# A change to a kernel

A Trainium2 kernel in raw Bass. Each change is traced through the code before it is run; then its result is given, and at the end why.

## The inputs

From the reference program:

~~~python
D_MODEL = 2048
BATCH = 1
SEQ = 256
DEPTH = 1
DEC_BATCH = 8
DEC_SEQ = 4
PAST_LEN = 2048
PAGE_SIZE = 128
BRANCH_W = D_MODEL // 2
N_BRANCH = 5
S5_GROUP = 16
S5_GROUPS = BRANCH_W // S5_GROUP
S5_STATE = 64
HG_HEADS = 8
HG_DK = BRANCH_W // HG_HEADS
HG_DV = BRANCH_W // HG_HEADS
GLA_HEADS = 4
GLA_KEY_W = BRANCH_W // 2
GLA_DK = GLA_KEY_W // GLA_HEADS
GLA_DV = BRANCH_W // GLA_HEADS
GLA_RANK = 16
GLA_GATE_TEMP = 16.0
LRU_BLOCKS = 8
LRU_BW = BRANCH_W // LRU_BLOCKS
CONV_W = 4
LRU_C = 8.0
N_MEM = 256
MEM_HEADS = 4
MEM_HD = BRANCH_W // MEM_HEADS
CHUNK = 64
EPS = 1e-6
IN_SPLITS = (
    ("a_x", BRANCH_W), ("a_g", BRANCH_W),
    ("b_q", BRANCH_W), ("b_f", BRANCH_W), ("b_i", BRANCH_W), ("b_g", BRANCH_W),
    ("c_q", GLA_KEY_W), ("c_k", GLA_KEY_W), ("c_v", BRANCH_W), ("c_r", GLA_RANK), ("c_g", BRANCH_W),
    ("d_x", BRANCH_W), ("d_g", BRANCH_W),
    ("e_q", BRANCH_W), ("e_g", BRANCH_W),
)
IN_WIDTH = sum(w for _, w in IN_SPLITS)
~~~

The reference program's inputs, by name, type and shape:

~~~text
x_prompt: float32 [1, 256, 2048]
x_sample: float32 [8, 4, 2048]
mem_prompt: float32 [1, 256, 2048]
state_s5_re: float32 [1, 8, 64, 64]
state_s5_im: float32 [1, 8, 64, 64]
state_hgrn: float32 [1, 8, 8, 128, 128]
state_gla: float32 [1, 8, 4, 128, 256]
state_rglru: float32 [1, 8, 1024]
state_conv: float32 [1, 8, 3, 1024]
cache_mem_k: float32 [1, 8, 256, 4, 256]
cache_mem_v: float32 [1, 8, 256, 4, 256]
norm_pre: float32 [1, 2048]
norm_post: float32 [1, 2048]
w_in: float32 [1, 2048, 13328]
s5_lam_re: float32 [1, 64, 64]
s5_lam_im: float32 [1, 64, 64]
s5_log_dt: float32 [1, 64]
s5_b_re: float32 [1, 64, 64, 16]
s5_b_im: float32 [1, 64, 64, 16]
s5_c_re: float32 [1, 64, 16, 64]
s5_c_im: float32 [1, 64, 16, 64]
s5_d: float32 [1, 1024]
s5_w_glu: float32 [1, 1024, 1024]
hg_lb_logits: float32 [1, 1024]
hg_norm: float32 [1, 128]
gla_w_up: float32 [1, 16, 512]
gla_b_up: float32 [1, 512]
gla_norm: float32 [1, 256]
conv_w: float32 [1, 4, 1024]
conv_b: float32 [1, 1024]
lru_w_r: float32 [1, 8, 128, 128]
lru_b_r: float32 [1, 1024]
lru_w_i: float32 [1, 8, 128, 128]
lru_b_i: float32 [1, 1024]
lru_lam: float32 [1, 1024]
mem_norm: float32 [1, 2048]
w_mem_k: float32 [1, 2048, 1024]
w_mem_v: float32 [1, 2048, 1024]
w_branch: float32 [1, 5, 1024, 2048]
w_merge: float32 [1, 2048, 10240]
w_out: float32 [1, 2048, 2048]
~~~

## The kernel

This version passes the check below. Parts that the changes do not touch are left out, as marked.

~~~python
from contextlib import ExitStack
import numpy as np
import concourse.bass as bass
from concourse import mybir
F32 = mybir.dt.float32
F32R = mybir.dt.float32r
ACT = mybir.ActivationFunctionType
ALU = mybir.AluOpType
AX = mybir.AxisListType
P = 128
D_MODEL = 2048
SEQ, NB, NT = 256, 8, 4
TS = NB * NT
T = SEQ + TS
KT = D_MODEL // P
W = D_MODEL // 2
WT = W // P
N_MEM = 256
HD = 256
EPS = 1e-6
CHUNK = 64
LRU_C = 8.0
GLA_RANK = 16
UK = 8
SLOTS = 4
BLK = 4
BLOCKS = SEQ // BLK
COLS = T // BLK
N_SEQ = 1 + NB
GATES = 4
HALVES = [64, 32, 16, 8, 4, 2, 1]
ROUND = 12582912.0
TWO_PI = (6.28125, 0.0019350051879882812, 3.0199159819567e-07)
PI_IN = 3.1415925
DIAG, CROSS, FINAL = 7, 7, 8
MERGES = "EDCBA"
# ... lines 37 to 61 left out
ORDER = stream()
ONE_UNIT = ("bE", "bD", "bC", "bB", "bA", "glu")
UNIT, END, TURN, PLACE = {}, {}, {}, {}
# ... lines 65 to 69 left out
N_UNITS = _u
class Chain:
    def __init__(self, eng, sem):
        self.eng, self.sem, self.k = eng, sem, 0
    def link(self, ins):
        ins.then_inc(self.sem, 1)
        self.k += 1
        self.eng.wait_ge(self.sem, self.k)
def build(nc, t):
    ctx = ExitStack()
    with ctx:
        def sb(name, shape, dt=F32, stack=ctx):
            return stack.enter_context(nc.sbuf_tensor(name, shape, dt))
        sems = {}
        def S(name):
            if name not in sems:
                sems[name] = ctx.enter_context(nc.semaphore(name))
            return sems[name]
# ... lines 88 to 108 left out
        gate_t = sb("gate_t", [P, GATES, T])
        a_last = sb("a_last", [P, 2, 32, N_SEQ])
        a_d = sb("a_d", [P, WT])
        a_inj = a_last[:, :, :, 1:N_SEQ]
        lev_mask = levels[:, 0:1024].rearrange("p (l t) -> p l t", t=P)
        kc = acc[:].rearrange("p k t -> p (k t)")[:, 0:2 * NB * N_MEM].rearrange(
            "p (d b m) -> p d b m", d=2, b=NB)
        kT = acc[:].rearrange("p k t -> p (k t)")[:, 2 * NB * N_MEM:].rearrange("p (d m) -> p d m", d=2)
        st = ExitStack()
        br0_hi, br0_lo = sb("br0_hi", [P, WT, T], F32R, st), sb("br0_lo", [P, WT, T], F32R, st)
        st.close()
        sq = sb("sq", [P, KT, T], F32, st)
        st.close()
        z_hi, z_lo = sb("z_hi", [P, WT, T], F32R, st), sb("z_lo", [P, WT, T], F32R, st)
        st.close()
        x_res = sb("x_res", [P, KT, T])
        br1_hi, br1_lo = sb("br1_hi", [P, WT, T], F32R, st), sb("br1_lo", [P, WT, T], F32R, st)
        st.close()
        vc = sb("vc", [P, 2, NB, HD], F32, st)
        vT = sb("vT", [P, 2, N_MEM], F32, st)
        st.close()
        mem = sb("mem", [P, KT, N_MEM], F32, st)
        st.close()
        sb("home1", [P, KT, T])
        e_st = ExitStack()
        m_hi = sb("m_hi", [P, KT, N_MEM], F32R, e_st)
        m_lo = sb("m_lo", [P, KT, N_MEM], F32R, e_st)
        eq = sb("eq", [P, 2, SEQ], F32, e_st)
        eq_own = sb("eq_own", [P, 2, NB, 32], F32, e_st)
        vm = sb("vm", [P, 2, HD], F32, e_st)
        prob = sb("prob", [P, 4, N_MEM], F32, e_st)
        mx = sb("mx", [P, 4], F32, e_st)
        rs = sb("rs", [P, 4], F32, e_st)
        e_gate = gate_t[:].rearrange("p (b v) t -> p b v t", b=2)
        e_th = half_out
        pT = prob[:, 0:2]
        pT_own = prob[:, 2:4].rearrange("p m (h c) -> p m h c", h=2)
        o_own = prob[:, 0:2]
        st_in = sb("st_in", [P, 3, 32], F32, e_st)
        st_cs = sb("st_cs", [P, 2, 32], F32, e_st)
        st_A = sb("st_A", [P, 2, 32], F32, e_st)
        st_z = sb("st_z", [P, 2, 32], F32, e_st)
        st_a, st_th, st_n, st_abs, st_mag, st_den = (
            sb(f"st_{n}", [P, 32], F32, e_st)[:] for n in ("a", "th", "n", "abs", "mag", "den"))
        st_t = sb("st_t", [P, 2, 256], F32, e_st)
        set_up = ExitStack()
        st_w = sb("st_w", [P, 2, 2, 8, 16], F32, set_up)
        st_wide = sb("st_wide", [P, 2, 8, 32], F32, set_up)
        set_up.close()
        st_tab = sb("st_tab", [P, 2, 8, BLOCKS], F32, set_up)
        set_up.close()
        e_st.close()
        st_dt = st_in[:, 2]
        n_st = ExitStack()
        sb("n_pad", [P, KT, N_MEM], F32R, n_st)
        sq_m = sb("sq_m", [P, KT, N_MEM], F32, n_st)
        n_st.close()
        d_st = ExitStack()
        d_cols = sb("d_cols", [P, 8, WT], F32, d_st)
        d_sp = sb("d_sp", [P, 8, WT], F32, d_st)
        d_cbuf = sb("d_cbuf", [P, WT, NB, 3], F32, d_st)
        d_h0 = sb("d_h0", [P, WT, NB], F32, d_st)
        d_w = sb("d_w", [P, WT, 2, P], F32, d_st)
        d_xp = sb("d_xp", [P, SEQ + 3], F32, d_st)
        d_xs = sb("d_xs", [P, NB, NT + 3], F32, d_st)
        xc = sb("xc", [P, T], F32, d_st)
        d_r = sb("d_r", [P, T], F32, d_st)
        d_i = sb("d_i", [P, T], F32, d_st)
        d_a = sb("d_a", [P, T], F32, d_st)
        d_L = sb("d_L", [P, T], F32, d_st)
        d_t = sb("d_t", [P, T], F32, d_st)
        d_u = sb("d_u", [P, T], F32, d_st)
        d_gate = sb("d_gate", [P, T], F32, d_st)
        d_th = sb("d_th", [P, T], F32, d_st)
        d_inj = sb("d_inj", [P, NB], F32, d_st)
        d_hlast = sb("d_hlast", [P, WT, N_SEQ], F32, d_st)
        d_clast = sb("d_clast", [P, WT, N_SEQ, 3], F32, d_st)
        d_hseq, d_out = d_t, d_i
        d_st.close()
        g_st = ExitStack()
        g_X = sb("g_X", [P, 9, T], F32, g_st)
        g_prod = sb("g_prod", [P, 8, P], F32, g_st)
        g_att = sb("g_att", [P, 3, P], F32, g_st)
        g_atts = sb("g_atts", [TS, TS], F32, g_st)
        g_q = sb("g_q", [P, T], F32, g_st)
        g_k = sb("g_k", [P, T], F32, g_st)
        g_g = sb("g_g", [P, T], F32, g_st)
        g_b = sb("g_b", [P, T], F32, g_st)
        g_kT = sb("g_kT", [P, 3, P], F32, g_st)
        g_t = sb("g_t", [P, 4, T], F32, g_st)
        g_eb = sb("g_eb", [P, NB], F32, g_st)
        g_bb = sb("g_bb", [P, 1], F32, g_st)
        g_cols = sb("g_cols", [P, 8], F32, g_st)
        g_lb = sb("g_lb", [P, 4, WT], F32, g_st)
        g_vm = g_prod[0:TS].rearrange("p l t -> p (l t)")
        v_st = ExitStack()
        def values(name, nv):
            return (sb(f"{name}_S0", [P, NB, nv * P], F32, v_st), sb(f"{name}_v", [P, nv, T], F32, v_st),
                    sb(f"{name}_vT", [P, 3, nv * P], F32, v_st), sb(f"{name}_e", [P, nv, T], F32, v_st),
                    sb(f"{name}_o", [P, nv, T], F32, v_st), sb(f"{name}_Sp", [P, nv * P], F32, v_st))
        c_values = values("c", 2)
        g_wu = sb("g_wu", [GLA_RANK, 4, P], F32, v_st)
        g_r = sb("g_r", [GLA_RANK, T], F32, v_st)
        v_st.close()
# ... lines 213 to 237 left out
        w_scratch = nc.dram_tensor("w_scratch", (WT, P, 9, 2, P), F32, kind="Internal").ap()
        tab_scratch = nc.dram_tensor("tab_scratch", (P, 3, 32, BLOCKS), F32, kind="Internal").ap()
        ps = ctx.enter_context(nc.psum_tensor("ps", [P, 8, 512], F32))
# ... lines 241 to 245 left out
        def bank(key):
            return TURN[key] % 2
        def out_of(key, n=T):
            return ps[:, bank(key), 0:n]
        def frees(key):
            return bank_free[bank(key)]
        def wait_block(eng, *key):
            eng.wait_ge(units_done, END[key] + 1)
        def wait_taken(eng, *key):
            eng.wait_ge(bank_free[bank(key)], TURN[key] // 2 + 1)
        def by_seq(ap):
            return ap[:, SEQ:T].rearrange("p (b t) -> p b t", t=NT)
        def home(m):
            return ((br0_hi, br0_lo), (br1_hi, br1_lo))[m % 2] if m < 4 else (br1_hi, br1_lo)
        def heads_before(i, nv):
            return (i, i * 2) if nv == 2 else (i + 4, i + 8)
        block = ctx.enter_context(nc.Block())
        @block.sync
        def _(sp):
# ... lines 265 to 267 left out
            for u in range(N_UNITS):
                slot = u % SLOTS
                if u >= SLOTS:
                    sp.wait_ge(lo_ready, u - SLOTS + 1)
                sp.dma_start(raw[:, slot], t["w"][u].rearrange("p (k c) -> p k c", k=UK)).then_inc(landed[slot], 16)
                if u == SLOTS - 1:
                    for half in range(2):
# ... lines 275 to 277 left out
        def _(pool):
            link = Chain(pool, S("pool_steps")).link
            def load(dst, src, name):
                pool.dma_start(dst, src).then_inc(S(name), 16)
            def tt(op, out, a, b):
                return pool.tensor_tensor(out, a, b, op)
            def ts(out, a, s1, s2, op0, op1=ALU.bypass):
                return pool.tensor_scalar(out, a, s1, s2, op0, op1)
# ... lines 286 to 312 left out
                    link(pool.affine_select(out=mask, in_=mask, compare_op=ALU.is_ge, fill=0.0, base=base,
                                            pattern=[[a * sign, b] for a, b in pattern], channel_multiplier=sign))
            link(pool.memset(eq_own[:], 0.0))
            ts(in_half[:, 1], in_half[:, 0], -1.0, None, ALU.mult).then_inc(S("masks_ready"), 1)
            load(st_in[:], t["a_state"], "a_params")
            load(a_d[:], t["a_d"], "a_params")
            pool.wait_ge(S("a_params"), 32)
            lr, li = st_in[:, 0], st_in[:, 1]
            link(tt(ALU.mult, st_den, lr, lr))
            link(tt(ALU.mult, st_n, li, li))
            tt(ALU.add, st_den, st_den, st_n).then_inc(S("a_square"), 1)
            pool.wait_ge(S("a_square"), 1)
            pool.wait_ge(S("a_dt"), 1)
            link(tt(ALU.mult, st_a, lr, st_dt))
            link(tt(ALU.mult, st_th, li, st_dt))
            link(ts(st_n, st_th, float(1 / (2 * np.pi)), ROUND, ALU.mult, ALU.add))
            link(ts(st_n, st_n, -ROUND, None, ALU.add))
            for part in TWO_PI:
                link(ts(st_abs, st_n, -part, None, ALU.mult))
                link(tt(ALU.add, st_th, st_th, st_abs))
            ts(st_th, st_th, -PI_IN, PI_IN, ALU.max, ALU.min).then_inc(S("a_theta"), 1)
            pool.wait_ge(S("a_trig"), 4)
            pool.wait_ge(S("a_inverse"), 1)
            link(tt(ALU.mult, st_A[:, 0], st_mag, st_cs[:, 0]))
            link(tt(ALU.mult, st_A[:, 1], st_mag, st_cs[:, 1]))
            link(ts(st_abs, st_A[:, 0], -1.0, None, ALU.add))
            for k, (x, y, op) in enumerate(((st_abs, st_A[:, 1], ALU.add), (st_A[:, 1], st_abs, ALU.subtract))):
                link(tt(ALU.mult, st_a, x, lr))
                link(tt(ALU.mult, st_n, y, li))
                link(tt(op, st_a, st_a, st_n))
                link(tt(ALU.mult, st_z[:, k], st_a, st_den))
            def times(dst, src, by, n):
                m = by.shape[2]
                c, s = (by[:, k].unsqueeze(1).unsqueeze(3).to_broadcast([P, 2, m, n]) for k in range(2))
                t1, t2 = (st_t[:, x, 0:2 * m * n].rearrange("p (k a b) -> p k a b", k=2, b=n) for x in range(2))
                tt(ALU.mult, t1, src, c)
                link(tt(ALU.mult, t2, src, s))
                tt(ALU.subtract, dst[:, 0], t1[:, 0], t2[:, 1])
                link(tt(ALU.add, dst[:, 1], t1[:, 1], t2[:, 0]))
            def squared(x):
                link(tt(ALU.mult, st_a, x[:, 0], x[:, 0]))
                link(tt(ALU.mult, st_n, x[:, 1], x[:, 1]))
                link(tt(ALU.mult, x[:, 1], x[:, 0], x[:, 1]))
                link(ts(x[:, 1], x[:, 1], 2.0, None, ALU.mult))
                link(tt(ALU.subtract, x[:, 0], st_a, st_n))
            def keep(q, n, src, minus):
                for k in range(2):
                    if q or n:
                        pool.wait_ge(S(f"w_kept{k}"), (9 * q + n) * 16)
                    wide = st_wide[:, k]
                    link(tt(ALU.mult, wide.rearrange("p s (h c) -> p s h c", h=2),
                            src[:, k].unsqueeze(2).to_broadcast([P, 8, 2, 16]),
                            in_half[:, k if minus else 0].unsqueeze(1).unsqueeze(3).to_broadcast([P, 8, 2, 16])))
                    load(w_scratch[2 * q:2 * q + 2, :, n, k].rearrange("i p c -> p i c"),
                         wide.rearrange("p (i a) c -> p i (a c)", i=2), f"w_kept{k}")
            for q in range(4):
                own = slice(8 * q, 8 * q + 8)
                load(st_w[:, 0], t["a_b"][:, :, own], "a_b_landed")
                pool.wait_ge(S("a_b_landed"), 32 * q + 16)
                times(st_w[:, 1], st_w[:, 0], st_z[:, :, own], 16)
                keep(q, 0, st_w[:, 1], False)
                for p in range(1, 4):
                    times(st_w[:, (p + 1) % 2], st_w[:, p % 2], st_A[:, :, own], 16)
                    keep(q, p, st_w[:, (p + 1) % 2], False)
                load(st_w[:, 1], t["a_c"][:, :, own], "a_b_landed")
                pool.wait_ge(S("a_b_landed"), 32 * q + 32)
                keep(q, 4, st_w[:, 1], True)
                for p in range(1, 5):
                    times(st_w[:, (p + 1) % 2], st_w[:, p % 2], st_A[:, :, own], 16)
                    keep(q, 4 + p, st_w[:, (p + 1) % 2], True)
            for _ in range(2):
                squared(st_A)
                squared(st_cs)
                link(tt(ALU.mult, st_mag, st_mag, st_mag))
            for n in range(2):
                pool.wait_ge(S(f"w_kept{n}"), 36 * 16)
            h0 = st_w[:, 0].rearrange("p k s c -> p (k s c)")[:, 0:128].rearrange("p (k s b) -> p k s b", k=2, b=NB)
            for q in range(4):
                own = slice(8 * q, 8 * q + 8)
                load(h0, t["a_h0"][:, :, own], "a_b_landed")
                pool.wait_ge(S("a_b_landed"), 128 + 16 * q + 16)
                times(a_inj[:, :, own], h0, st_A[:, :, own], NB)
            for q in range(4):
                own = slice(8 * q, 8 * q + 8)
                turn = st_z[:, :, own]
                link(tt(ALU.mult, turn, st_cs[:, :, own], ones[:, 0:16].rearrange("p (k s) -> p k s", k=2)))
                if q:
                    pool.wait_ge(S("tab_kept"), 32 * q)
                link(pool.memset(st_tab[:, 0, :, 0:1], 1.0))
                link(pool.memset(st_tab[:, 1, :, 0:1], 0.0))
                for m in (1, 2, 4, 8, 16, 32):
                    parts = 2 if m == 32 else 1
                    for part in range(parts):
                        half = slice(part * 8 // parts, (part + 1) * 8 // parts)
                        times(st_tab[:, 0:2, half, m:2 * m], st_tab[:, 0:2, half, 0:m], turn[:, :, half], m)
                    if m < 32:
                        a, n = st_a[:, 0:8], st_n[:, 0:8]
                        link(tt(ALU.mult, a, turn[:, 0], turn[:, 0]))
                        link(tt(ALU.mult, n, turn[:, 1], turn[:, 1]))
                        link(tt(ALU.mult, turn[:, 1], turn[:, 0], turn[:, 1]))
                        link(ts(turn[:, 1], turn[:, 1], 2.0, None, ALU.mult))
                        link(tt(ALU.subtract, turn[:, 0], a, n))
                load(tab_scratch[:, 0:2, own], st_tab[:], "tab_kept")
                decays = st_t[:].rearrange("p a (b q) -> p (a b) q", q=BLOCKS)
                link(tt(ALU.mult, decays, st_mag[:, own].unsqueeze(2).to_broadcast([P, 8, BLOCKS]),
                        starts[:, 0:BLOCKS].unsqueeze(1).to_broadcast([P, 8, BLOCKS])))
                load(tab_scratch[:, 2, own], decays, "tab_kept")
            pool.wait_ge(S("tab_kept"), 128)
            pool.wait_ge(S("d_lo"), WT)
            load(t["out_lru"], d_hlast[:], "d_stored")
            load(t["out_conv"], d_clast[:], "d_stored")
            pool.wait_ge(S("d_stored"), 32)
            S0, Sp = c_values[0], c_values[5]
            load(g_cols[:], t["g_cols"], "g_params")
            load(g_lb[:, 0], t["lb"], "g_params")
            load(g_wu[:], t["w_up"], "g_params")
            for i in range(4):
                if i:
                    pool.wait_ge(S("g_stored"), i * 32)
                load(S0[:], t["gla"][i], "g_S0_landed")
                pool.wait_ge(S("g_new"), i + 1)
                load(t["out_gla_s"][i], S0[:], "g_stored")
                pool.wait_ge(S("g_Sp"), i + 1)
                load(t["out_gla_p"][i], Sp[:], "g_stored")
            pool.wait_ge(S("g_stored"), 4 * 32)
            def weights_of(i):
                load(a_w[i % 2][:], w_scratch[i], f"a_w{i % 2}")
            def tables_of(i):
                load(a_tab[:, i % 2], tab_scratch[:, :, 4 * i:4 * i + 4], f"a_tab{i % 2}")
                load(a_h0[:, i % 2], t["a_h0"][:, :, 4 * i:4 * i + 4], f"a_tab{i % 2}")
            S0, Sp = h_values[0], h_values[5]
            pool.wait_ge(S("g_lo"), 8)
            weights_of(0)
            for i in range(8):
                if i:
                    pool.wait_ge(S("g_stored"), i * 32 + 4 * 32)
                load(S0[:], t["hgrn"][i], "g_S0_landed")
                pool.wait_ge(S("g_new"), i + 5)
                load(t["out_hg_s"][i], S0[:], "g_stored")
                pool.wait_ge(S("g_Sp"), i + 5)
                load(t["out_hg_p"][i], Sp[:], "g_stored")
            pool.wait_ge(S("g_stored"), 12 * 32)
            pool.wait_ge(S("g_lo"), 16)
            tables_of(0)
            pool.memset(a_H[:, :, :, :, 0:1], 0.0).then_inc(S("a_H_clear"), 1)
            weights_of(1)
            tables_of(1)
            for i in range(2, WT):
                pool.wait_ge(S("a_H_ready"), i - 1)
                pool.wait_ge(S("a_h0_placed"), i - 1)
                tables_of(i)
                pool.wait_ge(S("a_y_done"), i - 1)
                weights_of(i)
            pool.wait_ge(S("a_z_lo"), WT)
            load(t["out_s5"], a_last[:], "a_stored")
            wait_block(pool, "glu", WT - 1)
            load(x_res[:], t["x"], "res_landed")
            for q in range(4):
                ks = slice(q * KT // 4, (q + 1) * KT // 4)
                pool.wait_ge(S("y_ready"), q + 1)
                load(t["out_y"][:, ks], acc[:, ks], "y_stored")
            pool.wait_ge(S("a_stored"), 16)
            pool.wait_ge(S("y_stored"), 64)
        @block.scalar
        def _(act):
            state = {"u": 0}
            def f(out, in_, func, sem, **kw):
                act.activation(out, in_, func, **kw).then_inc(sem if not isinstance(sem, str) else S(sem), 1)
            def upto(last):
                for u in range(state["u"], min(last + 1, N_UNITS)):
                    slot = u % SLOTS
                    act.wait_ge(landed[slot], (u // SLOTS + 1) * 16)
                    if u >= SLOTS:
                        act.wait_ge(units_done, u - SLOTS + 1)
                    f(w_hi[:, slot], raw[:, slot], ACT.Copy, hi_ready)
                state["u"] = max(state["u"], last + 1)
            def gate(x, n):
                g = MERGES.index(x) * KT + n
                wait_block(act, "g" + x, n)
                if g >= GATES:
                    act.wait_ge(merge_done, g - GATES + 1)
                f(gate_t[:, g % GATES], out_of(("g" + x, n)), ACT.Tanh, frees(("g" + x, n)), scale=0.5)
            def load(dst, src, name):
                act.dma_start(dst, src).then_inc(S(name), 16)
            def ahead(*key):
                upto(END[ORDER[PLACE[key] + 2]])
            def query(n):
                ahead("eq", n)
                wait_block(act, "eq", n)
                if n >= 2:
                    act.wait_ge(S("e_scores"), n // 2 * 2)
                else:
                    act.wait_ge(S("masks_ready"), 1)
                src = ps[:, bank(("eq", n))]
                f(eq[:, n % 2], src[:, 0:SEQ], ACT.Copy, "e_q", scale=HD ** -0.5)
                f(eq_own[:, n % 2, :, 0:NT], by_seq(src), ACT.Copy, frees(("eq", n)), scale=HD ** -0.5)
            def half_gate(n):
                ahead("eg", n)
                wait_block(act, "eg", n)
                if n:
                    wait_taken(act, "eg", n - 1)
                f(e_th[:], out_of(("eg", n)), ACT.Tanh, "e_th", scale=0.5)
# ... lines 515 to 554 left out
            for i in range(4):
# ... lines 556 to 591 left out
                for v in range(2):
                    if i < 3:
                        query(2 * i + 2 + v)
                    else:
                        ahead("gE", v)
                        if v == 0:
                            act.wait_ge(S("e_lo"), 3)
                        gate("E", v)
                act.wait_ge(S("e_pt"), i + 1)
# ... lines 601 to 618 left out
            ahead("gE", 2)
            act.wait_ge(S("e_lo"), 4)
            gate("E", 2)
            act.wait_ge(S("d_abs_lam"), 1)
# ... lines 623 to 654 left out
            def heads_of(i, nv):
                n, v0 = heads_before(i, nv)
                def w(name, per=1, k=1):
                    act.wait_ge(S("g_" + name), n * per + k)
                def wv(name, k):
                    act.wait_ge(S("g_" + name), v0 + k)
                return w, wv
            def split_values(i, nv, vals):
                w, _ = heads_of(i, nv)
                w("vt")
                for tt in range(2):
                    f(vals[2][:, tt], ps[:, 2 + tt, 0:nv * P], ACT.Copy, "g_vT")
                f(vals[2][0:TS, 2], ps[0:TS, 4, 0:nv * P], ACT.Copy, "g_vT")
            def distances(i, nv):
                w, _ = heads_of(i, nv)
                w("D")
                f(g_X[:, 0:5, 0:SEQ], g_X[:, 0:5, 0:SEQ], ACT.Exp, "g_E")
                f(g_X[:, 5:9, :], g_X[:, 5:9, :], ACT.Exp, "g_E")
                f(g_eb[:], by_seq(g_b)[:, :, NT - 1], ACT.Exp, "g_E")
            def turned_keys(i, nv):
                w, _ = heads_of(i, nv)
                w("kt")
                f(g_kT[:, 0:2], ps[:, 5, 0:2 * P].rearrange("p (a b) -> p a b", a=2), ACT.Copy, "g_kT")
                f(g_kT[0:TS, 2], ps[0:TS, 5, 2 * P:3 * P], ACT.Copy, "g_kT")
                f(g_att[:, 1], ps[:, 6, 0:P], ACT.Copy, "g_cross_out")
            def squares(i, nv, vals):
                w, _ = heads_of(i, nv)
                w("o")
                for v in range(nv):
                    f(vals[4][:, v], ps[:, 2 + v, 0:T], ACT.Square, "g_sq")
                w("Sp_raw")
                if i or nv == 1:
                    w("stored", 32, 0)
                f(vals[5][:], ps[:, 4, 0:nv * P], ACT.Copy, "g_Sp")
            def inverse_root(i, nv):
                w, _ = heads_of(i, nv)
                w("ssq")
                f(g_t[:, 2], ps[:, 7, 0:T], ACT.Ln, "g_ln_ms", scale=1.0 / (nv * P), bias=eps[:])
                w("ln_ms")
                f(g_t[:, 3], g_t[:, 2], ACT.Exp, "g_rstd", scale=-0.5)
            def high_outputs(i, nv, vals, hi):
                _, wv = heads_of(i, nv)
                for v in range(nv):
                    wv("out", v + 1)
                    f(hi[:, i * nv + v:i * nv + v + 1, :], vals[4][:, v:v + 1], ACT.Copy, "g_hi")
            u0 = UNIT["cr", 0]
            upto(u0 + 2)
            act.wait_ge(S("g_params"), 48)
            wait_block(act, "cr", 0)
            act.wait_ge(S("tab_kept"), 128)
            f(g_r[:], ps[0:GLA_RANK, bank(("cr", 0)), 0:T], ACT.Copy, frees(("cr", 0)))
            act.wait_ge(S("lb_shift"), 1)
            f(g_lb[:, 2], g_lb[:, 1], ACT.Exp, "lb_exp")
            for i in range(4):
                vals = c_values
                u0 = UNIT["ck", i]
                upto(u0 + 3)
                act.wait_ge(S("c_z"), i + 1)
                if i:
                    act.wait_ge(S("g_rstd"), i)
                bias = g_cols[:, i + 4:i + 5]
                f(g_t[:, 0], ps[:, 7, 0:T], ACT.Abs, "c_abs", bias=bias)
                f(g_t[:, 2], ps[:, 7, 0:T], ACT.Identity, "c_zb", bias=bias)
# ... lines 718 to 801 left out
            def inputs_of(i):
                wait_block(act, "ax", i)
                if i >= 2:
                    act.wait_ge(S("a_y_done"), i - 1)
                f(a_ud[:, i % 2], out_of(("ax", i)), ACT.Copy, frees(("ax", i)))
            def weights_of(i):
                act.wait_ge(S("a_prep"), i + 1)
                for half in range(2):
                    f(a_B[:, 2 * half:2 * half + 2], ps[:, 4 + half].rearrange("p (n k s) -> p n k s", n=2, k=2), ACT.Copy, "a_B")
                act.wait_ge(S(f"a_tab{i % 2}"), 32 * (i // 2 + 1))
                f(a_H[:, i % 2, :, :, BLOCKS:COLS], a_h0[:, i % 2], ACT.Copy, "a_h0_placed")
            def outputs_of(i):
                act.wait_ge(S("a_y_done"), i + 1)
                if i:
                    act.wait_ge(S("a_z_lo"), i)
                f(a_y[:], ps[:, 6, 0:T], ACT.Copy, "a_y")
                f(a_gs[:], ps[:, 6, 0:T], ACT.Square, "a_y")
            def soft(i):
                act.wait_ge(S("a_inner"), i + 1)
                f(a_th, a_gs[:], ACT.Tanh, "a_tanh", scale=float(np.sqrt(2 / np.pi)))
            def high_inputs(i):
                act.wait_ge(S("a_z2"), i + 1)
                f(z_hi[:, i:i + 1, :], a_th.unsqueeze(1), ACT.Copy, "a_z_hi", scale=0.5)
# ... lines 825 to 888 left out
        def _(dve):
            link = Chain(dve, S("dve_steps")).link
            state = {"u": 0}
            def sg(ins, name):
                ins.then_inc(S(name) if isinstance(name, str) else name, 1)
            def mul(out, a, b):
                return dve.tensor_tensor(out, a, b, ALU.mult)
            def add(out, a, b):
                return dve.tensor_tensor(out, a, b, ALU.add)
            def sub(out, a, b):
                return dve.tensor_tensor(out, a, b, ALU.subtract)
            def ts(out, a, s1, s2, op0, op1=ALU.bypass):
                return dve.tensor_scalar(out, a, s1, s2, op0, op1)
            def stt(out, a, s, b, op0, op1):
                return dve.scalar_tensor_tensor(out=out, in0=a, scalar=s, in1=b, op0=op0, op1=op1)
            def upto(last):
                for u in range(state["u"], min(last + 1, N_UNITS)):
                    slot = u % SLOTS
                    dve.wait_ge(hi_ready, u + 1)
                    sg(sub(w_lo[:, slot], raw[:, slot], w_hi[:, slot].bitcast(F32)), lo_ready)
                state["u"] = max(state["u"], last + 1)
            def low(dst, src, scale, high):
                return stt(dst, src, scale, high.bitcast(F32), ALU.mult, ALU.subtract)
            def weigh(x, n):
                m = MERGES.index(x)
                g = m * KT + n
                wait_block(dve, "b" + x, n)
                wait_taken(dve, "g" + x, n)
                if g:
                    dve.wait_ge(merge_done, g)
                key = ("b" + x, n)
                sg(stt(half_out[:], gate_t[:, g % GATES], 1.0, out_of(key), ALU.add, ALU.mult), frees(key))
                wait_taken(dve, *key)
                dst, src = acc[:, n], half_out[:]
                if m == 0:
                    ins = ts(dst, src, 0.5, None, ALU.mult)
                else:
                    ins = stt(dst, src, 0.5, dst, ALU.mult, ALU.add)
                sg(ins, merge_done)
# ... lines 928 to 934 left out
            def normed(q):
                for k in range(4 * q, 4 * q + 4):
                    sg(stt(acc[:, k], acc[:, k], norm_cols[:, 0, k:k + 1], rstd[:], ALU.mult, ALU.mult), "normed")
            def split(q):
                ks = slice(q * 4, q * 4 + 4)
                dve.wait_ge(S("high"), q + 1)
                sg(sub(h_lo[:, ks], acc[:, ks], h_hi[:, ks].bitcast(F32)), "split")
# ... lines 942 to 958 left out
            def gated(n):
                key = ("eg", n)
                dve.wait_ge(S("e_th"), n + 1)
                if n >= 4:
                    dve.wait_ge(S("e_lo"), n // 2 - 1)
                sg(stt(e_gate[:, n // 2 % 2, n % 2], e_th[:], 1.0, out_of(key), ALU.add, ALU.mult), frees(key))
            for half in range(2):
# ... lines 966 to 975 left out
            for i in range(4):
# ... lines 977 to 1004 left out
                dve.wait_ge(S("e_out"), i + 1)
                sg(low(br0_lo[:, 2 * i:2 * i + 2, :], e_gate[:, i % 2], 0.5, br0_hi[:, 2 * i:2 * i + 2, :]), "e_lo")
            dve.wait_ge(S("d_params"), 64)
            lam = d_cols[:, 7]
# ... lines 1009 to 1081 left out
            def silu(nth, key, e):
                dve.wait_ge(S("g_ge"), nth)
                link(ts(e, e, 1.0, None, ALU.add))
                link(dve.reciprocal(e, e))
                sg(mul(e, e, out_of(key)), frees(key))
            def halves(ap, h):
                n = T if 2 * h <= NT else SEQ
                return ap[:, 0:n].rearrange("p (b two h) -> p b two h", two=2, h=h), n // (2 * h)
            def heads_of(i, nv):
                n, v0 = heads_before(i, nv)
                def w(name, per=1, k=1):
                    dve.wait_ge(S("g_" + name), n * per + k)
                def wv(name, k):
                    dve.wait_ge(S("g_" + name), v0 + k)
                return w, wv
            def level_distances(ls):
                for l in ls:
                    h = HALVES[l]
                    (bv, n), (xv, _) = halves(g_b, h), halves(g_X[:, l], h)
                    mid = bv[:, :, 0, h - 1:h].to_broadcast([P, n, h])
                    if h == CHUNK:
                        dve.tensor_copy(xv[:, :, 1], bv[:, :, 1])
                    else:
                        sub(xv[:, :, 1], bv[:, :, 1], mid)
                    ins = sub(xv[:, :, 0], mid, bv[:, :, 0])
                link(ins)
# ... lines 1108 to 1122 left out
            def keys_and_queries(ls):
                for l in ls:
                    h = HALVES[l]
                    (xv, _), (qv, _), (kv, _) = halves(g_X[:, l], h), halves(g_q, h), halves(g_k, h)
                    mul(xv[:, :, 1], xv[:, :, 1], qv[:, :, 1])
                    ins = mul(xv[:, :, 0], xv[:, :, 0], kv[:, :, 0])
                return ins
            def end_keys_and_queries():
                cross, final = g_X[:, CROSS], g_X[:, FINAL]
                mul(cross[:, 0:P], cross[:, 0:P], g_k[:, 0:P])
                mul(cross[:, P:T], cross[:, P:T], g_q[:, P:T])
                sg(mul(final, final, g_k[:]), "g_X")
            def attention(i, nv, n):
                w, _ = heads_of(i, nv)
                w("levels", 3, 1 + 2 * n)
                link(mul(g_prod[:].rearrange("p l t -> p (l t)"), ps[:, 2:4].rearrange("p a t -> p (a t)"),
                         levels[:, 0:1024]))
                sg(dve.tensor_reduce(g_att[:, 2 * n], g_prod[:].rearrange("p l t -> p t l"), AX.X, ALU.add), "g_att")
                w("att", 3, 1 + 2 * n)
                if n == 0:
                    w("levels", 3, 2)
                    own = g_prod[0:TS, 0:3, 0:TS]
                    link(mul(own, ps[0:TS, 4, 0:3 * TS].rearrange("p (l t) -> p l t", t=TS), lev_mask[0:TS, 5:8, 0:TS]))
                    sg(dve.tensor_reduce(g_atts[:], own.rearrange("p l t -> p t l"), AX.X, ALU.add), "g_att")
                    w("att", 3, 2)
            def own_values(i, nv, vals, half):
                w, wv = heads_of(i, nv)
                n = NB // nv
                if half:
                    wv("up", half)
                else:
                    w("vT", 3, 3)
                sg(mul(g_vm.rearrange("p (b v) -> p b v", v=nv * P),
                       vals[2][0:TS, 2].unsqueeze(1).to_broadcast([TS, n, nv * P]),
                       in_seq[:, half * n:(half + 1) * n].unsqueeze(2).to_broadcast([TS, n, nv * P])), "g_vm")
            def new_states(i, nv, vals, half):
                w, wv = heads_of(i, nv)
                n = NB // nv
                wv("up", half + 1)
                if half == 0:
                    w("o")
                for b in range(n):
                    s = vals[0][:, half * n + b]
                    ins = stt(s, s, g_eb[:, half * n + b:half * n + b + 1], up[:, b * nv * P:(b + 1) * nv * P],
                              ALU.mult, ALU.add)
                sg(ins, "g_new" if half == nv - 1 else "g_half_new")
            def outputs(i, nv, vals):
                w, _ = heads_of(i, nv)
                w("rstd")
                for v in range(nv):
                    link(mul(vals[4][:, v], ps[:, 2 + v, 0:T], g_t[:, 3]))
                    gain = g_cols[:, v:v + 1] if nv == 2 else g_cols[:, 2:3]
                    sg(stt(vals[4][:, v], vals[4][:, v], gain, vals[3][:, v], ALU.mult, ALU.mult), "g_out")
            def low_outputs(i, nv, vals, hi, lo):
                _, wv = heads_of(i, nv)
                for v in range(nv):
                    wv("out", v + 1)
                    wv("hi", v + 1)
                    br = slice(i * nv + v, i * nv + v + 1)
                    sg(low(lo[:, br, :], vals[4][:, v:v + 1], 1.0, hi[:, br, :]), "g_lo")
            weigh("E", 15)
            dve.wait_ge(S("g_params"), 48)
            sg(sub(g_lb[:, 1], g_lb[:, 0], g_lb[:, 0]), "lb_shift")
            upto(UNIT["cr", 0] + 3)
            dve.wait_ge(S("lb_exp"), 1)
            link(dve.reciprocal(g_lb[:, 3], g_lb[:, 2]))
            link(mul(g_lb[:, 3], g_lb[:, 3], g_lb[:, 2]))
            link(sub(g_lb[:, 0], g_lb[:, 3], g_lb[:, 3]))
            link(ts(g_lb[:, 1], g_lb[:, 0], -1.0, 1.0, ALU.mult, ALU.add))
            for i in range(4):
                vals = c_values
                u0 = UNIT["ck", i]
                if i:
                    weigh("D", 4 * i - 1)
                upto(u0 + 3)
                dve.wait_ge(S("c_l1"), i + 1)
                link(stt(g_g[:], g_t[:, 2], 0.0, g_t[:, 3], ALU.min, ALU.subtract))
                link(ts(g_g[:], g_g[:], 1.0 / 16.0, None, ALU.mult))
                link(dve.tensor_tensor_scan(g_b[:], chunks[:], g_g[:], 0.0, ALU.mult, ALU.add))
                upto(u0 + 4)
                level_distances((0, 1, 2, 3))
                upto(u0 + 5)
                level_distances((4, 5, 6))
                end_distances()
                upto(u0 + 9)
                w, _ = heads_of(i, 2)
                w("E", 3, 3)
                wait_taken(dve, "cq", i)
                keys_and_queries((0, 1, 2, 3))
                upto(u0 + 10)
                keys_and_queries((4, 5, 6))
                end_keys_and_queries()
                upto(u0 + 13)
                attention(i, 2, 0)
                upto(u0 + 14)
                silu(2 * i + 1, ("cg", 2 * i), vals[3][:, 0])
                upto(u0 + 15)
                attention(i, 2, 1)
                own_values(i, 2, vals, 0)
                upto(u0 + 16)
                silu(2 * i + 2, ("cg", 2 * i + 1), vals[3][:, 1])
                upto(u0 + 17)
                new_states(i, 2, vals, 0)
                own_values(i, 2, vals, 1)
                upto(u0 + 18)
                weigh("D", 4 * i)
                new_states(i, 2, vals, 1)
                outputs(i, 2, vals)
                upto(u0 + 20)
# ... lines 1232 to 1236 left out
            for i in range(8):
# ... lines 1238 to 1252 left out
                sg(ts(g_t[:, 0], g_g[:], -1.0, 40.0, ALU.mult, ALU.min), "b_kz")
                bound, rest = g_lb[:, 0, i:i + 1], g_lb[:, 1, i:i + 1]
                dve.wait_ge(S("b_em"), i + 1)
                sg(ts(g_t[:, 1], g_t[:, 1], bound, rest, ALU.mult, ALU.add), "b_mixed")
# ... lines 1257 to 1283 left out
            def taps(i):
                dve.wait_ge(S("a_prep"), i + 1)
                raw_taps = ps[:, 7].rearrange("p (n g c) -> p n g c", n=4, g=8)
                link(mul(a_K[:].rearrange("p n (g c) -> p n g c", g=8), raw_taps,
                         in_group[:].unsqueeze(1).unsqueeze(3).to_broadcast([P, 4, 8, 16])))
                sg(stt(a_K[:, 0], ident[:], a_d[:, i:i + 1], a_K[:, 0], ALU.mult, ALU.add), "a_K")
# ... lines 1290 to 1319 left out
            def inner(i):
                dve.wait_ge(S("a_y"), 2 * i + 2)
                link(ts(a_gs[:], a_gs[:], 0.044715, 1.0, ALU.mult, ALU.add))
                sg(mul(a_gs[:], a_gs[:], a_y[:]), "a_inner")
            def soft(i):
                dve.wait_ge(S("a_tanh"), i + 1)
                sg(stt(a_th, a_th, 1.0, a_y[:], ALU.add, ALU.mult), "a_z2")
                dve.wait_ge(S("a_z2"), i + 1)
                link(mul(zg[:, i:i + 1, :], a_th.unsqueeze(1), a_gate[:].unsqueeze(1)))
                dve.wait_ge(S("a_z_hi"), i + 1)
                sg(low(z_lo[:, i:i + 1, :], a_th.unsqueeze(1), 0.5, z_hi[:, i:i + 1, :]), "a_z_lo")
# ... lines 1331 to 1385 left out
        def _(pe):
            def mm(out, a, b, start=True, stop=True):
                return pe.matmul(out, a, b, start=start, stop=stop)
            def sg(ins, name):
                ins.then_inc(S(name) if isinstance(name, str) else name, 1)
            def project(key, x_hi, x_lo, n=T, wait_x=()):
# ... lines 1392 to 1395 left out
                for u in range(n_units):
                    slot = (UNIT[key] + u) % SLOTS
                    pe.wait_ge(lo_ready, UNIT[key] + u + 1)
                    for k in range(UK):
# ... lines 1400 to 1402 left out
                        first, last = kt == 0, kt == n_units * UK - 1
                        mm(out, w_hi[:, slot, k], x_hi[:, kt], first, False)
                        mm(out, w_lo[:, slot, k], x_hi[:, kt], False, False)
                        ins = mm(out, w_hi[:, slot, k], x_lo[:, kt], False, last)
                    sg(ins, units_done)
            def h(name, n):
                project((name, n), h_hi, h_lo)
            def gate(x, n):
                h("g" + x, n)
            def branch(x, n):
                project(("b" + x, n), *home(MERGES.index(x)))
# ... lines 1414 to 1489 left out
            for i in range(WT):
# ... lines 1491 to 1506 left out
                else:
                    pe.wait_ge(S("e_lo"), 4)
                    branch("E", 0)
                branch("E", 2 * i + 1)
            def heads_of(i, nv):
                n, v0 = heads_before(i, nv)
                def w(name, per=1, k=1):
                    pe.wait_ge(S("g_" + name), n * per + k)
                def wv(name, k):
                    pe.wait_ge(S("g_" + name), v0 + k)
                return w, wv
            def turn_values(i, nv, vals, key):
                w, wv = heads_of(i, nv)
                wait_taken(pe, *key)
                if i or nv == 1:
                    wv("out", 0)
                    w("new", 1, 0)
                    w("Sp", 1, 0)
                for v in range(nv):
                    for tt in range(2):
                        pe.transpose(ps[:, 2 + tt, v * P:(v + 1) * P], vals[1][:, v, tt * P:(tt + 1) * P], ident[:])
                    ins = pe.transpose(ps[0:TS, 4, v * P:(v + 1) * P], vals[1][:, v, SEQ:T], ident[:])
                sg(ins, "g_vt")
            lev = ps[:, 2:4].rearrange("p a (l t) -> p (a l) t", t=P)
            def pairs(tok):
                for l in range(7):
                    mm(lev[:, l], g_X[:, l, tok], g_X[:, l, tok])
                sg(mm(lev[:, DIAG], g_k[:, tok], g_q[:, tok]), "g_levels")
            def first_pairs(i, nv):
                w, _ = heads_of(i, nv)
                w("X")
                w("vT", 3, 3)
                pairs(slice(0, P))
                for n, (a, b) in enumerate(((g_X[:, 5], g_X[:, 5]), (g_X[:, 6], g_X[:, 6]), (g_k, g_q))):
                    ins = mm(ps[0:TS, 4, n * TS:(n + 1) * TS], a[:, SEQ:T], b[:, SEQ:T])
                sg(ins, "g_levels")
                mm(ps[:, 6, 0:P], g_X[:, CROSS, 0:P], g_X[:, CROSS, P:2 * P])
                for tt in range(2):
                    pe.transpose(ps[:, 5, tt * P:(tt + 1) * P], g_X[:, FINAL, tt * P:(tt + 1) * P], ident[:])
                sg(pe.transpose(ps[0:TS, 5, 2 * P:3 * P], g_X[:, FINAL, SEQ:T], ident[:]), "g_kt")
            def second_pairs(i, nv):
                w, _ = heads_of(i, nv)
                w("att", 3, 1)
                pairs(slice(P, 2 * P))
            def mixed(i, nv, vals):
# ... lines 1552 to 1554 left out
                w("cross_out")
                pe.wait_ge(S("g_S0_landed"), n * 16 + 16)
                for v in range(nv):
                    out, val = ps[:, 2 + v], lambda m: vals[2][:, m, v * P:(v + 1) * P]
# ... lines 1559 to 1568 left out
            def updates(i, nv, half):
                w, wv = heads_of(i, nv)
                wv("vm", half + 1)
                if half:
                    pe.wait_ge(S("g_half_new"), i + 1)
                mm(ps[:, 5], g_kT[0:TS, 2], g_vm[:, 0:512])
                sg(mm(ps[:, 6], g_kT[0:TS, 2], g_vm[:, 512:1024]), "g_up")
            def sum_squares(i, nv, vals):
                _, wv = heads_of(i, nv)
                wv("sq", nv)
                for v in range(nv):
                    ins = mm(ps[:, 7, 0:T], ones[:], vals[4][:, v], v == 0, v == nv - 1)
                sg(ins, "g_ssq")
            h("cr", 0)
            for i in range(4):
                if i == 0:
                    pe.wait_ge(S("g_params"), 48)
                    wait_taken(pe, "cr", 0)
                else:
                    w, _ = heads_of(i, 2)
                    w("rstd", 1, 0)
                sg(mm(ps[:, 7, 0:T], g_wu[:, i], g_r[:]), "c_z")
                h("ck", i)
                h("cq", i)
                h("cv", 2 * i)
                h("cv", 2 * i + 1)
                turn_values(i, 2, c_values, ("cv", 2 * i + 1))
                gate("D", 4 * i)
                first_pairs(i, 2)
                h("cg", 2 * i)
                second_pairs(i, 2)
                h("cg", 2 * i + 1)
                mixed(i, 2, c_values)
                updates(i, 2, 0)
                if i == 0:
                    pe.wait_ge(S("d_lo"), WT)
                branch("D", 4 * i)
                sum_squares(i, 2, c_values)
                updates(i, 2, 1)
                gate("D", 4 * i + 1)
# ... lines 1609 to 1646 left out
            def by_block(ap):
                return ap.rearrange("p (q j) -> p q j", j=BLK)
            def inputs(i):
                wait_taken(pe, "ax", i)
                pe.wait_ge(S("a_B"), 2 * i + 2)
                u = by_block(a_ud[:, i % 2])
                for k in range(2):
                    for n in range(4):
                        for pair in range(4):
                            rows = slice(32 * pair, 32 * pair + 32)
                            ins = mm(ps[:, 2 + pair, k * COLS:(k + 1) * COLS], a_B[rows, n, k], u[rows, :, BLK - 1 - n],
                                     n + k == 0, n + k == BLK)
                sg(ins, "a_S")
# ... lines 1660 to 1710 left out
SPLITS = (("a_x", W), ("a_g", W), ("b_q", W), ("b_f", W), ("b_i", W), ("b_g", W), ("c_q", W // 2), ("c_k", W // 2),
          ("c_v", W), ("c_r", GLA_RANK), ("c_g", W), ("d_x", W), ("d_g", W), ("e_q", W), ("e_g", W))
NAMES = {"eq": "e_q", "eg": "e_g", "dx": "d_x", "dg": "d_g", "cq": "c_q", "ck": "c_k", "cv": "c_v", "cg": "c_g",
         "hf": "b_f", "hq": "b_q", "hi": "b_i", "hg": "b_g", "ax": "a_x", "ag": "a_g"}
def blocks(w):
    rows, cols = w.shape
    return w.reshape(rows // (UK * P), UK, P, cols // P, P).transpose(3, 0, 2, 1, 4).reshape(cols // P, -1, P, UK * P)
def tiles(a):
    a = a.reshape(*a.shape[:-1], -1, P)
    return np.moveaxis(np.moveaxis(a, -1, 0), -1, 1)
def layout(x):
# ... lines 1722 to 1730 left out
    wb.update(ek=blocks(g["w_mem_k"]), ev=blocks(g["w_mem_v"]), cr=blocks(low_rank), glu=blocks(g["s5_w_glu"]),
              out=blocks(g["w_out"]))
# ... lines 1733 to 1737 left out
    def cache(a):
        return a.reshape(NB, N_MEM, 4, HD).transpose(2, 0, 1, 3)
# ... lines 1740 to 1745 left out
    out = {
# ... lines 1747 to 1752 left out
        "d_w": np.stack([g["lru_w_r"], g["lru_w_i"]], 2).transpose(1, 0, 2, 3),
        "g_cols": np.concatenate([tiles(g["gla_norm"]), tiles(g["hg_norm"]), tiles(g["hg_norm"]), tiles(g["gla_b_up"])], 1),
        "lb": tiles(g["hg_lb_logits"]),
        "w_up": g["gla_w_up"].reshape(GLA_RANK, 4, P),
        "gla": g["state_gla"].transpose(1, 2, 0, 3), "hgrn": g["state_hgrn"].transpose(1, 2, 0, 3),
        "a_state": np.stack([states(flat(g["s5_lam_re"])), states(flat(g["s5_lam_im"])),
                             states(np.repeat(g["s5_log_dt"], 64))], 1),
# ... lines 1760 to 1764 left out
OUTPUTS = {"out_y": (P, KT, T), "out_mem_k": (4, P, 2, N_MEM), "out_mem_v": (4, P, 2, N_MEM),
# ... lines 1766 to 1768 left out
def kernel(**inputs):
# ... lines 1770 to 1773 left out
    t = {name: nc.dram_tensor(f"in_{name}", a.shape, F32, kind="ExternalInput").ap() for name, a in arrays.items()}
    t.update({name: nc.dram_tensor(name, shape, F32, kind="ExternalOutput").ap() for name, shape in OUTPUTS.items()})
# ... lines 1776 to 1791 left out
~~~

## The check

Each version is built for the chip and then run in the instruction-level simulator with its race detector on. The run must end, and the outputs must be finite and agree with the reference within bounds. A version can fail by a data race, a semaphore race, a deadlock, NaN or inf, wrong values, a read of memory that it has not written, or a refusal by the build. The simulator fills memory that was never written with NaN and refuses most reads of bytes that still belong to an earlier tile.

## Change 1, to the kernel above

~~~diff
--- before.py
+++ after.py
@@ -153,7 +153,7 @@
         st_t = sb("st_t", [P, 2, 256], F32, e_st)
         set_up = ExitStack()
         st_w = sb("st_w", [P, 2, 2, 8, 16], F32, set_up)
-        st_wide = sb("st_wide", [P, 2, 8, 32], F32, set_up)
+        st_wide = sb("st_wide", [P, 3, 8, 32], F32, set_up)
         set_up.close()
         st_tab = sb("st_tab", [P, 2, 8, BLOCKS], F32, set_up)
         set_up.close()
@@ -357,14 +357,15 @@
                 link(tt(ALU.subtract, x[:, 0], st_a, st_n))
             def keep(q, n, src, minus):
                 for k in range(2):
-                    if q or n:
-                        pool.wait_ge(S(f"w_kept{k}"), (9 * q + n) * 16)
-                    wide = st_wide[:, k]
+                    turn, slot = divmod(2 * (9 * q + n) + k, 3)
+                    if turn:
+                        pool.wait_ge(S(f"w_kept{slot}"), turn * 16)
+                    wide = st_wide[:, slot]
                     link(tt(ALU.mult, wide.rearrange("p s (h c) -> p s h c", h=2),
                             src[:, k].unsqueeze(2).to_broadcast([P, 8, 2, 16]),
                             in_half[:, k if minus else 0].unsqueeze(1).unsqueeze(3).to_broadcast([P, 8, 2, 16])))
                     load(w_scratch[2 * q:2 * q + 2, :, n, k].rearrange("i p c -> p i c"),
-                         wide.rearrange("p (i a) c -> p i (a c)", i=2), f"w_kept{k}")
+                         wide.rearrange("p (i a) c -> p i (a c)", i=2), f"w_kept{slot}")
             for q in range(4):
                 own = slice(8 * q, 8 * q + 8)
                 load(st_w[:, 0], t["a_b"][:, :, own], "a_b_landed")
@@ -384,8 +385,8 @@
                 squared(st_A)
                 squared(st_cs)
                 link(tt(ALU.mult, st_mag, st_mag, st_mag))
-            for n in range(2):
-                pool.wait_ge(S(f"w_kept{n}"), 36 * 16)
+            for n in range(3):
+                pool.wait_ge(S(f"w_kept{n}"), 24 * 16)
             h0 = st_w[:, 0].rearrange("p k s c -> p (k s c)")[:, 0:128].rearrange("p (k s b) -> p k s b", k=2, b=NB)
             for q in range(4):
                 own = slice(8 * q, 8 * q + 8)
@@ -418,18 +419,20 @@
                         starts[:, 0:BLOCKS].unsqueeze(1).to_broadcast([P, 8, BLOCKS])))
                 load(tab_scratch[:, 2, own], decays, "tab_kept")
             pool.wait_ge(S("tab_kept"), 128)
+            pool.wait_ge(S("e_lo"), 4)
+            S0, Sp = c_values[0], c_values[5]
+            load(g_cols[:], t["g_cols"], "g_params")
+            load(g_lb[:, 0], t["lb"], "g_params")
+            load(g_wu[:], t["w_up"], "g_params")
+            load(S0[:], t["gla"][0], "g_S0_landed")
             pool.wait_ge(S("d_lo"), WT)
             load(t["out_lru"], d_hlast[:], "d_stored")
             load(t["out_conv"], d_clast[:], "d_stored")
             pool.wait_ge(S("d_stored"), 32)
-            S0, Sp = c_values[0], c_values[5]
-            load(g_cols[:], t["g_cols"], "g_params")
-            load(g_lb[:, 0], t["lb"], "g_params")
-            load(g_wu[:], t["w_up"], "g_params")
             for i in range(4):
                 if i:
                     pool.wait_ge(S("g_stored"), i * 32)
-                load(S0[:], t["gla"][i], "g_S0_landed")
+                    load(S0[:], t["gla"][i], "g_S0_landed")
                 pool.wait_ge(S("g_new"), i + 1)
                 load(t["out_gla_s"][i], S0[:], "g_stored")
                 pool.wait_ge(S("g_Sp"), i + 1)
@@ -1181,6 +1184,7 @@
                     br = slice(i * nv + v, i * nv + v + 1)
                     sg(low(lo[:, br, :], vals[4][:, v:v + 1], 1.0, hi[:, br, :]), "g_lo")
             weigh("E", 15)
+            dve.wait_ge(S("d_stored"), 32)
             dve.wait_ge(S("g_params"), 48)
             sg(sub(g_lb[:, 1], g_lb[:, 0], g_lb[:, 0]), "lb_shift")
             upto(UNIT["cr", 0] + 3)
~~~

### Trace

1. The hunks in order.
- `st_wide` goes from 2 to 3 slots, 2048 to 3072 bytes per partition, in `set_up`.
- `keep` numbers its 72 stores and uses slot = number mod 3, with semaphores `w_kept0..2`.
- The final wait becomes 3 semaphores at 24*16.
- On the pool queue, the loads of `g_cols`, `g_lb[:, 0]`, `g_wu` and the first `c_S0` move above `d_lo`, behind `e_lo >= 4`. The S0 load in the loop is kept only for i > 0.
- DVE gains `wait_ge(S("d_stored"), 32)` before its `g_params` wait.

2. Slot arithmetic. q=0,n=0 gives numbers 0 and 1: turn 0, slots 0 and 1, no wait. n=1 gives 2 (turn 0, slot 2) and 3 (turn 1, slot 0, waits `w_kept0` >= 16). A middle trip, q=2,n=0, gives 36 (turn 12, slot 0, waits 192) and 37 (slot 1, waits 192). The last, q=3,n=8, gives 70 (turn 23, slot 1) and 71 (turn 23, slot 2), both waiting 368. Before turn t exactly t stores were issued on that slot, so 16*t is the full total and no later store can fill it in. The Trainium skill's DMA page warns that two DMAs in flight on one semaphore make a partial count meaningless; here at most one is in flight per semaphore.

3. Final wait: 72/3 = 24 stores per slot, 24*16 = 384 on each of three semaphores. All `w_scratch` writes have landed before `weights_of(0)` reads them on the same queue. `w_kept2` is created by `S` at first use. No printed line waits for 36*16 any more.

4. Does the third slot touch other data? Offsets from the base of `e_st`, in bytes, alignment padding left out: `m_hi` 0, `m_lo` 16384, `eq` 32768, `eq_own` 34816, `vm` 36864, `prob` 38912, `mx`/`rs` 43008, `st_in` 43040, `st_cs` 43424, `st_A` 43680, `st_z` 43936, six columns from 44192, `st_t` 44960, `st_w` 47008, `st_wide` 49056 to 52128. `st_tab` reuses 47008 to 51104. It is first written after the three final waits, so the stores from `st_wide` have finished. The new 1024 bytes lie past every other e-phase buffer.

5. Space. The e region was 51104 and is now 52128, alignment padding left out. Persistent large tensors: `acc`, `x_res`, `home1` at 18432 each, `h_hi`/`h_lo` about 36864, `raw`/`w_hi`/`w_lo` about 49152, `gate_t` 4608: 145920. `levels`, `ident`, `ones`, `chunks`, `starts`, `rstd`, `half_out`, `a_last` and small ones add roughly 14 KB. That gives about 212 KB against about 212992 usable. The declarations in the cut lines 88 to 108 and the a-phase ones are not printed, so the sum is not exact; it points to a fit, with little room.

6. Do the early loads land on live d-phase buffers? `d_st`, alignment padding left out: `d_cols` 0, `d_sp` 256, `d_cbuf` 512, `d_h0` 1280, `d_w` 1536, `d_xp` 9728, `d_xs` 10764, then nine rows of 1152 from 10988 to 21356, `d_inj`, `d_hlast` 21388, `d_clast` 21676 to 22540. `g_st`, likewise: `g_X` 0, `g_prod` 10368, `g_att` 14464, `g_atts` 16000, `g_q` 16128, `g_k`, `g_g`, `g_b` to 20736, `g_kT` to 22272, `g_t` to 26880, `g_eb`, `g_bb` to 26916, `g_cols` to 26948, `g_lb` to 27076. Then `c_S0` to 35268, `c_v` 37572, `c_vT` 40644, `c_e` 42948, `c_o` 45252, `c_Sp` 46276, `g_wu` 48324, `g_r` 49476. All four loaded tensors start above 26900, over 4 KB past `d_clast`. Alignment padding cannot close that gap. The suspicion closes on these offsets.

7. Do they land on live e-phase buffers? `g_cols`, `g_lb` and most of `c_S0` cover `m_lo`; the rest of `c_S0` covers `eq` and the start of `eq_own`. `e_lo` reaches 4 after `dve.wait_ge(S("e_out"), i + 1)` with i=3, the last head's output. The PE reads of `eq`, `eq_own` and the memory operands feed scores, probabilities and that output, so they precede it. The middle lines of the E loops are left out. `g_wu` (46276 to 48324) covers the tail of `st_t` and the start of `st_tab`; their stores are covered by `pool.wait_ge(S("tab_kept"), 128)`, 4 trips of 32, just above.

8. Which orders did the old `g_params` carry? It implied `d_lo >= 8` and `d_stored`; now it does not. `d_hlast`/`d_clast` lie under `g_kT` and `g_t`, and d buffers lie under `g_X`. DVE: the added wait for 32, the full total of two stores, precedes every g-phase write. ACT: after `g_params` it writes `g_r` (47172+1152 = 48324 upward), clear of d and guarded by its own `tab_kept` wait. Next it waits `lb_shift`, which DVE raises only after `d_stored`. Its writes of `g_lb[:, 2]`, then `g_t[:, 0]`, come later. ACT is therefore closed.

9. PE writes no SBUF, but `mm(ps[:, 7, 0:T], g_wu[:, i], g_r[:])` writes bank 7. Could a d-phase read of that bank still be open? PE first runs `h("cr", 0)` and `wait_taken(pe, "cr", 0)`. The bank is freed by ACT's `g_r` copy, which sits after all ACT's d-phase work in its FIFO queue. For DVE, the `cr` units need `lo_ready`. The printed `upto(UNIT["cr", 0] + 3)` stands after `d_stored`, though an earlier cut line may cover some of these units. `cr` also reuses a bank that earlier blocks freed, one of them, `bE` 14, through DVE's late weighing. The D lines are cut, so this rests on the printed order; nothing printed shows an open reader.

10. First state load. `g_S0_landed` gets 16 early, then one per i from 1 to 3, total 64 as before; the hgrn loop continues from there. PE's `n * 16 + 16` keeps its meaning. For i>0 the load follows `g_stored >= 32*i`, so S0 is stored before it is overwritten. For i=0 nothing else writes `c_S0` between its load and `new_states`.

11. Deadlock? The pool waits `e_lo` 4, then `d_lo` 8. Both come from DVE before its new wait. E and D work needs nothing from the pool queue after `tab_kept`, in the printed lines. The pool then issues the d stores without waiting for DVE, so `d_stored` reaches 32. The `g_params` loads are issued earlier than before. No cycle.

12. Weighing. Slot rotation and counts are exact, and every load target is outside the d region. The riskiest new access is the `c_S0` load under `m_lo` and `eq` while D runs, closed by `pool.wait_ge(S("e_lo"), 4)`. The lost order from `g_params` is restored by `dve.wait_ge(S("d_stored"), 32)` and, for ACT, by `lb_shift`. What remains is space in the unprinted declarations and an unprinted PSUM reader in D. The forecast is that the version passes.

Verdict before the run: it passes the check (chance of passing: 85 in 100).

### Result

The version passed the check. It also gave the right result on a Trainium2 chip.

## Why change 1 passed

A near version failed with a data race:

~~~text
RaceCondition: Single-core race (core 0)
WRITE(g_cols) without proper synchronization with prior op READ(m_lo) which is PE instruction #1729, but this WRITE is only synchronized with PE instructions through #212. The current op is SDMA packets on SWDGE queue 0 (qPoolDynamic) engines 0,1,2,3,4,5,6,7,8,9,10,11,12,13,14,15 (#95 on engine 0).
Prior Instruction I-11085 :  PE Matmult out=[dt.float32@ps_set+512:[[4096, 128], [1, 256]]] in=[dt.float32r@m_lo_set+2560:[[4096, 128], [1, 256]], dt.float32r@w_hi_set+3328:[[4096, 128], [1, 128]]] start_tensor_calc=False stop_tensor_calc=False tile_size=(128, 128) tile_position=(0, 0) 
[cut]
~~~

From that version to this one:

~~~diff
--- before.py
+++ after.py
@@ -420,4 +420,5 @@
                 load(tab_scratch[:, 2, own], decays, "tab_kept")
             pool.wait_ge(S("tab_kept"), 128)
+            pool.wait_ge(S("e_lo"), 4)
             S0, Sp = c_values[0], c_values[5]
             load(g_cols[:], t["g_cols"], "g_params")
~~~

The riskiest edit hoists the loads of `g_cols`, `g_lb[:, 0]`, `g_wu` and the first `S0` above `pool.wait_ge(S("d_lo"), WT)`. They miss the d buffers but overlay E-phase memory.

From the printed shapes, alignment padding left out, `g_cols` is at bytes 26916 to 26948 of the shared region. `m_lo` occupies 16384 to 32768. The message's read at `m_lo_set+2560`, 256 elements long, is bytes 26624 to 27648 if the offset counts 4-byte elements, so it contains `g_cols`.

Without the extra line the pool passes `tab_kept` and writes while PE is ordered only through #212; the m_lo matmul is #1729. That run lacks only `pool.wait_ge(S("e_lo"), 4)`. DVE raises the fourth `e_lo` after `e_out` of i=3, downstream of the last head's matmuls. The PE lines between are left out, but the detector accepted the order.

Hoisting also removed what `g_params` used to imply: that the stores of `d_hlast` and `d_clast` had landed. `dve.wait_ge(S("d_stored"), 32)` restores it for DVE, and ACT gets it through `lb_shift` before writing `g_t`. That line's absence is not run.

The rule, from the code and message: a DMA write over reused bytes needs, against another engine's compute readers, a wait that follows those old readers. The DMA page adds that only the full semaphore total proves landing.

The trace in hindsight. The forecast was right. Step 7 decided it, naming `m_lo` under the early loads and the `e_lo` wait; step 8 found the order lost from `g_params`.

Step 8 is false in "(47172+1152 = 48324 upward)": alignment padding left out, `g_r` starts at 46276+2048 = 48324 and ends at 49476; 47172 is no boundary. Its conclusion stands.

The remaining offsets, alignment padding left out, and the slot counts (72 stores, 24 per slot, 384) recount correctly. Step 5 guessed the small tensors. Steps 7, 9 and 11 rested partly on left-out E and D lines; step 9's "DVE's late weighing" was a guess. The pass settles, for this build and simulation, the space doubt, the open bank 7 reader and the deadlock.

To carry over. When a DMA load is hoisted above a wait, check its target bytes against every earlier buffer overlaid there, not just the phase that wait guarded. Then check what other engines inferred from the load's semaphore.
